# A change to a kernel

A Trainium2 kernel in raw Bass. Each change is traced through the code before it is run; then its result is given, and at the end why.

## The inputs

From the reference program:

~~~python
D_MODEL = 1024
BATCH = 1
SEQ = 256
DEPTH = 1
CTX_LEN = 256
GRID_W = 64
EPS = 1e-6
N_MOD = 6
GDN_HEADS = 8
GDN_HEAD_DIM = 128
GDN_WIDTH = GDN_HEADS * GDN_HEAD_DIM
GDN_CHUNK = 64
CONV_SIZE = 3
GLA_HEADS = 4
GLA_KEY_DIM = D_MODEL // 2
GLA_VALUE_DIM = D_MODEL
GLA_DK = GLA_KEY_DIM // GLA_HEADS
GLA_DV = GLA_VALUE_DIM // GLA_HEADS
GLA_GATE_RANK = 16
GLA_GATE_NORMALIZER = 16.0
GLA_CHUNK = 64
N_EXPERTS = 32
TOP_K = 4
D_EXPERT = D_MODEL
SWIGLU_LIMIT = 7.0
SWIGLU_ALPHA = 1.702
MOE_BLOCK = 128
IN_SPLITS = (GDN_WIDTH, GDN_WIDTH, GDN_WIDTH, GDN_WIDTH, 2 * GDN_HEADS, 2 * GDN_HEADS,
             GLA_KEY_DIM, GLA_KEY_DIM, GLA_VALUE_DIM, GLA_VALUE_DIM, 2 * GLA_GATE_RANK, 2 * D_MODEL)
D_IN = 4 * GDN_WIDTH + 4 * GDN_HEADS + 2 * GLA_KEY_DIM + 2 * GLA_VALUE_DIM + 2 * GLA_GATE_RANK + 2 * D_MODEL
F32 = jnp.float32
_first_inputs = first_inputs
_narrow_inputs = first_inputs
DEPTH_2 = 2
N_META = 16
A_HEAD_DIM = 64
A_W = D_MODEL // 2
IDX_HEADS = 8
def setup_inputs(seed=0):
    out = dict(first_inputs(seed))
    for name, value in second_inputs(seed + 1).items():
        if name != "x":
            out[name + "_2"] = value
    return out
def setup_inputs(seed=0):
    import zlib
    import numpy as np
    out = dict(_drawn_inputs(seed))
    spreads = {}
    factors = {'diff_lambda_2': 4.054}
    for name, (base, spread) in spreads.items():
        noise = np.random.default_rng([zlib.crc32(name.encode()), seed]).standard_normal(out[name].shape)
        drawn = base * np.exp(spread * noise) if base else spread * noise
        out[name] = jnp.asarray(drawn.astype(out[name].dtype))
    for name, factor in factors.items():
        out[name] = (out[name] * factor).astype(out[name].dtype)
    return out
~~~

## The kernel

This version passes the check below. Parts that the changes do not touch are left out, as marked.

~~~python
import contextlib
import math
import concourse.bass as bass
import numpy as np
from concourse import mybir
from concourse.alu_op_type import AluOpType as ALU
F32 = mybir.dt.float32
FR = mybir.dt.float32r
U32 = mybir.dt.uint32
ACT = mybir.ActivationFunctionType
AX = mybir.AxisListType
P = 128
D = 1024
KT = D // P
CTX, LAT = 256, 256
TOK = CTX + LAT
EPS = 1e-6
C = 64
NT = TOK // P
GDN_H, GLA_H = 8, 4
LEVELS = 7
# ... lines 22 to 38 left out
K_ID, K_ONE, K_BLK = 0, 128, 256
# ... lines 40 to 48 left out
K_N = K_QUAD + Q
HP = P // 2
# ... lines 51 to 84 left out
        for lv in range(LEVELS - 1):
# ... lines 86 to 93 left out
    cs = np.stack([np.tile(np.cos(ang), (4, 1)), np.tile(np.sin(ang), (4, 1))], 1).astype(np.float32)
# ... lines 95 to 123 left out
def stage(nc, names, held=()):
    with contextlib.ExitStack() as ctx:
        sems = [ctx.enter_context(nc.semaphore(n)) for n in names.split()]
# ... lines 127 to 131 left out
            def _(dve):
                for s in every[0::4]:
                    dve.sem_clear(s)
            @block.scalar
            def _(act):
                for s in every[1::4]:
                    act.sem_clear(s)
            @block.tensor
            def _(pe):
                for s in every[2::4]:
                    pe.sem_clear(s)
            @block.sync
            def _(sp):
                for s in every[3::4]:
                    sp.sem_clear(s)
# ... lines 147 to 149 left out
        def _(dve):
            for s in sems[0::4]:
                dve.sem_clear(s)
        @block.scalar
        def _(act):
            for s in sems[1::4]:
                act.sem_clear(s)
        @block.tensor
        def _(pe):
            for s in sems[2::4]:
                pe.sem_clear(s)
        @block.sync
        def _(sp):
            for s in sems[3::4]:
                sp.sem_clear(s)
def rsqrt_stage(nc, tag, ps, src, tiles, n, width, ones, sq, rinv, mean_of, eps=EPS):
    with stage(nc, f"{tag}_sq {tag}_sum {tag}_var {tag}_std {tag}_inv") as (block, squared, summed, var, std, inv):
        @block.vector
        def _(dve):
            for k in range(tiles):
                dve.tensor_tensor(sq[:, k, :n], src(k), src(k), ALU.mult).then_inc(squared, 1)
            dve.wait_ge(summed, 1)
            dve.tensor_scalar(rinv, ps[:, :n], 1.0 / mean_of, eps, ALU.mult, ALU.add).then_inc(var, 1)
            dve.wait_ge(std, 1)
            dve.reciprocal(rinv, rinv).then_inc(inv, 1)
        @block.tensor
        def _(pe):
            for k in range(tiles):
                pe.wait_ge(squared, k + 1)
                ins = pe.matmul(ps[:, :n], ones, sq[:, k, :n], start=(k == 0), stop=(k == tiles - 1))
            ins.then_inc(summed, 1)
        @block.scalar
        def _(act):
            act.wait_ge(var, 1)
            act.activation(rinv, rinv, ACT.Sqrt).then_inc(std, 1)
def both_types(ctx, nc, name, shape):
    with nc.sbuf_tensor(name, shape, F32) as plain:
        pass
    return plain, ctx.enter_context(nc.sbuf_tensor(f"{name}_r", shape, FR))
class Split:
    def __init__(self, raw, lo, hi, xs):
        self.raw, self.lo, self.hi, self.xs = raw, lo, hi, xs
    @classmethod
    def alloc(cls, ctx, nc, name, n):
        raw, lo = both_types(ctx, nc, f"{name}_raw", [P, KT, 8 * P])
        hi = ctx.enter_context(nc.sbuf_tensor(f"{name}_hi", [P, RING_HI, 8 * P], FR))
        xs = ctx.enter_context(nc.sbuf_tensor(f"{name}_xs", [P, RING_HI, 2, n], FR))
        return cls(raw, lo, [hi[:, i, :] for i in range(RING_HI)], xs)
def split_project(nc, tag, ps, buf, wview, blocks, tiles, rhs, n, evac):
    cols = tiles * P
    raw, lo, hi, xs = buf.raw, buf.lo, buf.hi, buf.xs
    loads = " ".join(f"{tag}_load{k}" for k in range(KT))
    with stage(nc, f"{tag}_used {tag}_mm {tag}_out {tag}_hi {tag}_lo {loads}") as (block, used, done, taken, his, los, *loaded):
        @block.sync
        def _(sp):
            with sp.Fori(0, blocks) as b:
                for k in range(KT):
                    sp.wait_ge(used, b * KT + (k + 1))
                    sp.dma_start(raw[:, k, :cols], wview(b, k)).then_inc(loaded[k], 16)
        @block.scalar
        def _(act):
            with act.Fori(0, blocks) as b:
                for k in range(KT):
                    act.wait_ge(loaded[k], b * 16 + 16)
                    act.wait_ge(used, b * KT + (k + 1 + KT - RING_HI))
                    act.activation(xs[:, k % RING_HI, 0, :n], rhs(b, k), ACT.Copy).then_inc(his, 1)
                    act.activation(hi[k % RING_HI][:, :cols], raw[:, k, :cols], ACT.Copy).then_inc(his, 1)
        @block.tensor
        def _(pe):
            pe.sem_inc(used, KT)
            with pe.Fori(0, blocks) as b:
                for k in range(KT):
                    pe.wait_ge(los, b * 2 * KT + 2 * (k + 1))
                    x_hi, x_lo = xs[:, k % RING_HI, 0, :n], xs[:, k % RING_HI, 1, :n]
                    for m in range(tiles):
                        w_hi = hi[k % RING_HI][:, m * P:(m + 1) * P]
                        w_lo = lo[:, k, m * P:(m + 1) * P]
                        if k == 0:
                            pe.wait_ge(taken, b * tiles + (m + 1))
                        pe.matmul(ps[m][:, :n], w_hi, x_hi, start=(k == 0), stop=False)
                        pe.matmul(ps[m][:, :n], w_hi, x_lo, start=False, stop=False)
                        ins = pe.matmul(ps[m][:, :n], w_lo, x_hi, start=False, stop=(k == KT - 1))
                        if k == KT - 1:
                            ins.then_inc(done, 1)
                    if k < KT - 1:
                        ins.then_inc(used, 1)
                pe.wait_ge(done, b * tiles + tiles)
                pe.sem_inc(used, 1)
        @block.vector
        def _(dve):
            def rest(b, k):
                dve.wait_ge(his, b * 2 * KT + 2 * (k + 1))
                dve.tensor_tensor(xs[:, k % RING_HI, 1, :n], rhs(b, k), xs[:, k % RING_HI, 0, :n].bitcast(F32),
                                  ALU.subtract).then_inc(los, 1)
                dve.tensor_tensor(lo[:, k, :cols], raw[:, k, :cols], hi[k % RING_HI][:, :cols].bitcast(F32),
                                  ALU.subtract).then_inc(los, 1)
            def take(b):
                for m in range(tiles):
                    dve.wait_ge(done, b * tiles + (m + 1))
                    evac(dve, ps[m], m, b).then_inc(taken, 1)
            dve.sem_inc(taken, tiles)
            for k in range(AHEAD):
                rest(0, k)
            if blocks > 1:
                with dve.Fori(0, blocks - 1) as b:
                    for k in range(AHEAD, KT):
                        rest(b, k)
                    for k in range(AHEAD):
                        rest(b + 1, k)
                    take(b)
            for k in range(AHEAD, KT):
                rest(blocks - 1, k)
            take(blocks - 1)
RING_HI = 4
# ... lines 264 to 266 left out
def build(nc, a, out):
    with contextlib.ExitStack() as ctx:
        def sb(name, shape, c=ctx, dt=F32):
            return c.enter_context(nc.sbuf_tensor(name, shape, dt))
        ps = Banks(ctx.enter_context(nc.psum_tensor("banks", [P, 8, 512], F32)))
        con = sb("con", [P, K_N])
        vec = sb("vec", [P, 8 * P])
        xT = sb("xT", [P, KT, LAT])
        modT = sb("modT", [P, 48, 2])
        metaT = sb("metaT", [P, KT, META])
        cs = sb("cs", [P, KT, 2])
        rows_stored = ctx.enter_context(nc.semaphore("bias_rows_stored"))
        wba_in = ctx.enter_context(nc.semaphore("wba_in"))
        lr_in = ctx.enter_context(nc.semaphore("lr_in"))
        head0_in = ctx.enter_context(nc.semaphore("gla_w0"))
        ident, ones = con[:, K_ID:K_ID + P], con[:, K_ONE:K_ONE + P]
        ring = ctx.enter_context(contextlib.ExitStack())
        with contextlib.ExitStack() as mix:
            hT, hT_lo = both_types(mix, nc, "hT", [P, KT, TOK])
            wba = sb("wba", [P, KT, 32], mix)
            wg = sb("wg", [3 * 16, GLA_H * P], mix)
            with nc.sbuf_tensor("lrT", [3 * 16, TOK], F32) as lrT:
                pass
            spare = sb("mg_spare", [P, TOK], mix, FR)
            yaT = sb("yaT", [P, GDN_H, LAT], mix)
            with contextlib.ExitStack() as early:
                first = First(early, nc, hT_lo)
# ... lines 294 to 300 stand in the diff
        ring.close()
        second(nc, a, ps, con, vec, xT, metaT, rows_stored, ident, ones, out)
class First:
    def __init__(self, ctx, nc, hT_lo):
        def sb(name, shape, dt=F32):
            return ctx.enter_context(nc.sbuf_tensor(name, shape, dt))
        self.gcon = sb("gcon", [P, G_N])
        self.rowc = sb("rowc", [P, 2, 2 * GDN_H])
        with nc.sbuf_tensor("hot2", [32, 2 * T2], F32) as self.hot, nc.sbuf_tensor("rel2", [32, 12], F32) as self.rel:
            pass
        self.XT = sb("XT", [P, 2, 3 * P])
        with nc.sbuf_tensor("meta_tok", [META, D], F32) as self.meta:
            pass
        self.X = sb("X", [P, 2, NT, P])
        with nc.sbuf_tensor("tokens", [P, NT, D], F32) as self.tokens:
            pass
        self.hT_hi, self.hT_lo = sb("hT_hi", [P, KT, TOK], FR), hT_lo
        with nc.sbuf_tensor("lw0", [P, KT, 6 * P], F32) as self.head0:
            pass
        self.w_raw, self.w_lo = both_types(ctx, nc, "gdn_w", [P, 4, KT, P])
        self.w_hi = sb("gdn_w_hi", [P, W_HI, KT, P], FR)
        self.w_ready = ctx.enter_context(nc.semaphore("ba_w"))
        self.hot_in = ctx.enter_context(nc.semaphore("ba_hot"))
        self.loaded = [ctx.enter_context(nc.semaphore(f"gdn_w{n}")) for n in range(4)]
# ... lines 325 to 327 left out
W_HI = 3
def prepare(nc, a, ps, con, vec, xT, modT, cs, hT, wba, wba_in, first, ident, ones):
    with contextlib.ExitStack() as ctx:
        def sb(name, shape):
            return ctx.enter_context(nc.sbuf_tensor(name, shape, F32))
# ... lines 333 to 335 left out
        sq = hT
# ... lines 337 to 362 left out
        mod_in = [ctx.enter_context(nc.semaphore(f"mod_in{k}")) for k in range(KT)]
        def quarter(g):
            return slice(g * Q, (g + 1) * Q)
# ... lines 366 to 371 left out
            def _(sp):
                sp.dma_start(con[:, :], a["k_con"]).then_inc(con_in, 16)
                sp.dma_start(tokens[:, 0:2, :], a["ctx"].rearrange("a (t p) d -> p (a t) d", p=P)).then_inc(tok_in, 16)
                sp.dma_start(tokens[:, 2:4, :], a["x"].rearrange("a (t p) d -> p (a t) d", p=P)).then_inc(tok_in, 16)
                for k in range(KT):
                    sp.dma_start(ring[:, k, :], a["w_mod"][0][k * P:(k + 1) * P, 0:4 * 512]).then_inc(mod_in[k], 16)
                sp.dma_start(wba[:, :, :], a["w_in"][0, :, COL_BETA:COL_BETA + 32].rearrange("(k p) n -> p k n", p=P)).then_inc(wba_in, 16)
                for n in range(4):
                    first.load(sp, a, 0, n)
                for d, (al, dt) in enumerate((("a_log_f", "dt_bias_f"), ("a_log_b", "dt_bias_b"))):
                    for n, x in enumerate((al, dt)):
                        sp.dma_start(first.rowc[:, n, d * GDN_H:(d + 1) * GDN_H], a[x].broadcast_to([P, GDN_H])).then_inc(first.w_ready, 16)
                sp.dma_start(first.gcon[:, :], a["k_gdn"]).then_inc(first.w_ready, 16)
                sp.dma_start(first.hot[:, :], a["k_hot"]).then_inc(first.hot_in, 16)
                sp.dma_start(first.rel[:, :], a["rel_bias_2"]).then_inc(first.hot_in, 16)
                sp.dma_start(first.meta[:, :], a["meta_2"]).then_inc(first.hot_in, 16)
            @block.gpsimd
            def _(pool):
                pool.memset(pairs[:, :, :], 0.0).then_inc(latent, 1)
                pool.wait_ge(tok_v, KT)
                pool.tensor_copy(xT[:, :, :], allT[:, :, CTX:TOK]).then_inc(latent, 1)
# ... lines 393 to 488 left out
def gdn(nc, a, ps, con, vec, hT, yaT, metaT, wba, wba_in, wg, lrT, lr_in, head0_in, first, rows_stored, ident, ones):
    w_in = a["w_in"]
    H = GDN_H
    with contextlib.ExitStack() as ctx:
        def sb(name, shape):
            return ctx.enter_context(nc.sbuf_tensor(name, shape, F32))
        def sems(names):
            return [ctx.enter_context(nc.semaphore(f"gdn_{n}")) for n in names.split()]
# ... lines 497 to 516 left out
        qT = sb("qT", [P, LAT])
# ... lines 518 to 532 left out
        gcon, hot, rel, meta, rowc, loaded, XT, X = first.gcon, first.hot, first.rel, first.meta, first.rowc, first.loaded, first.XT, first.X
        w_raw, w_lo, w_hi, hT_hi, hT_lo = first.w_raw, first.w_lo, first.w_hi, first.hT_hi, first.hT_lo
# ... lines 535 to 557 left out
        def rows_of(g):
            return slice(g * HP, (g + 1) * HP)
        TILES = [(t, g, b) for t in range(2) for g, b in ((0, 0), (1, 1), (0, 1), (1, 0))]
        eye = gcon[:, G_EYE:G_EYE + HP].unsqueeze(1).broadcast_to([P, NT, HP])
        (k_mm, v_mm, q_mm, z_mm, k_tr, q_tr, v_tr, kT_mm, qT_mm, gram_mm, qk_mm, m_tr, x_mm, up_mm, w_mm, u_mm,
         ws_mm, su_mm, o_mm, f_tr) = sems(
            "k_mm v_mm q_mm z_mm k_tr q_tr v_tr kT_mm qT_mm gram_mm qk_mm m_tr x_mm up_mm w_mm u_mm ws_mm su_mm o_mm f_tr")
        (k_in, v_in, q_in, z_in, silu_k, silu_v, silu_q, silu_z, dec_ex, attd_ex, eg_ex, x_sb, w_sb, squared, std,
         v_sb, kT_sb, qT_sb, o_sb) = sems(
            "k_in v_in q_in z_in silu_k silu_v silu_q silu_z dec_ex attd_ex eg_ex x_sb w_sb squared std v_sb kT_sb qT_sb o_sb")
        (conv, m_v, tt_v, var_v, rin_v, k_v, q_v, on_v, vn_v, s_v, att_v, qg_v, y_v) = sems(
# ... lines 569 to 575 stand in the diff
        part = kT
        def quarter(g):
            return slice(g * Q, (g + 1) * Q)
        NL = LEVELS - 1
        K_AT = ((0, 1), (2, 3), (4,), (5,), (6,), (7,))
        def w_round(act, h, n):
            u = 4 * h + n
            act.wait_ge(loaded[n], 16 * (h + 1))
            if u >= W_HI:
                act.wait_ge((k_mm, v_mm, q_mm, z_mm)[(u - W_HI) % 4], (u - W_HI) // 4 + 1)
            act.activation(w_hi[:, u % W_HI, :, :], w_raw[:, n, :, :], ACT.Copy).then_inc(w_hi_a, 1)
        def w_rest(dve, h, n):
            u = 4 * h + n
            dve.wait_ge(w_hi_a, u + 1)
            dve.tensor_tensor(w_lo[:, n, :, :], w_raw[:, n, :, :], w_hi[:, u % W_HI, :, :], ALU.subtract).then_inc(w_lo_v, 1)
        def project(pe, h, n, out, lo, ks):
            u = 4 * h + n
            for k in ks:
# ... lines 594 to 597 left out
                hi = w_hi[:, u % W_HI, k, :]
# ... lines 599 to 678 left out
        with nc.Block(no_gpsimd_drain=True) as block:
# ... lines 680 to 814 left out
            def _(sp):
                gates_sp(sp)
                for h in range(2, H):
                    for n, used in enumerate((k_mm, v_mm, q_mm, z_mm)):
                        sp.wait_ge(used, h)
                        first.load(sp, a, h, n)
                    i = 2 * (h - 2)
                    sp.wait_ge(brow_v, 2)
                    sp.dma_start(a["bias_rows"][:, i:i + 2, :].rearrange("p h s -> h p s"),
                                 brow[i:i + 2, :].unsqueeze(1).broadcast_to([2, P, 2 * T2])).then_inc(rows_stored, 16)
                sp.wait_ge(z_mm, H)
                load_head0(sp, w_in, first.head0, head0_in)
                sp.wait_ge(rows_stored, 16 * (H - 2))
            @block.tensor
            def _(pe):
# ... lines 830 to 845 left out
                for s in range(-1, H + 1):
                    if s == 0:
                        pe.wait_ge(brow_v, 3)
                    if live(s):
# ... lines 850 to 858 left out
                        for lv in range(1, LEVELS):
# ... lines 860 to 891 left out
                            for d in range(2):
                                pe.wait_ge(x_sb, 2 * NL * s + 2 * (lv - 1) + d + 1)
                                if last:
                                    for t in range(NT):
                                        at0 = (t // 2 + 1) * P + d * HP
# ... lines 897 to 899 left out
                                else:
                                    for t, g, b in TILES:
                                        at0 = t * (P + HP) + HP + g * HP
# ... lines 903 to 906 left out
                    if live(s + 2) and not live(s):
                        pe.wait_ge(z_in, s + 2)
                        project(pe, s + 2, 0, ps[6][:, :], 0, range(KT)).then_inc(k_mm, 1)
                    if live(s):
                        for d in range(2):
                            pe.wait_ge(tt_v, 2 * LEVELS * s + 2 * NL + d + 1)
# ... lines 913 to 919 left out
                                ins = pe.matmul(ps[2 + d][:, t * P:(t + 1) * P], Tt[:, d, t, :], vb[:, d, t, :],
                                                start=(t == 0), stop=True, skip_group_check=True)
# ... lines 922 to 930 stand in the diff
                            pe.wait_ge(ready, s + 2)
                            if n == 2 and live(s) and live(s + 2):
                                pe.wait_ge(row_act, 2 * (s + 2) + 2)
                            for t in range(lo, NT):
                                ins = pe.transpose(ps[b][:, (t - lo) * P:(t - lo + 1) * P], acc[:, n, t * P:(t + 1) * P], ident)
# ... lines 936 to 938 left out
                    for i in range(KT):
                        if live(s + 2):
                            ins = project(pe, s + 2, 1, ps[6][:, :], 0, (i,))
                            if i == KT - 1:
                                ins.then_inc(v_mm, 1)
# ... lines 944 to 1085 left out
            def _(dve):
# ... lines 1087 to 1090 left out
                for s in range(-1, H + 1):
                    if live(s):
                        for lv in range(LEVELS):
# ... lines 1094 to 1106 left out
                            if lv == 0:
# ... lines 1108 to 1111 left out
                                for d in range(2):
                                    dve.tensor_tensor(att[:, d, :, :], tiled(ps[7][:, LAT:TOK], 2), attd[:, d, :, :],
# ... lines 1114 to 1116 left out
                                for d in range(2):
                                    dve.tensor_tensor(qg[:, d, :], qT[:, :], eg[:, d, :], ALU.mult).then_inc(qg_v, 1)
                            if live(s + 1):
# ... lines 1120 to 1129 stand in the diff
                    def new_rows(i):
                        if live(s):
                            for d in range(2):
# ... lines 1133 to 1242 left out
                        pool.tensor_tensor(kd[:, d, :, :], ktok[:, :, :], over(EREST, d, h), ALU.mult).then_inc(kd_p, 1)
        clear_all(nc, (k_mm, v_mm, q_mm, z_mm, k_tr, q_tr, v_tr, kT_mm, qT_mm, gram_mm, qk_mm, m_tr, x_mm, up_mm, w_mm, u_mm,
                       ws_mm, su_mm, o_mm, f_tr, k_in, v_in, q_in, z_in, silu_k, silu_v, silu_q, silu_z, dec_ex, attd_ex, eg_ex,
# ... lines 1246 to 1295 stand in the diff
                sp.dma_start(wh[h % 2][:, :, at0:at0 + width], w_in[0, :, h * width + col:(h + 1) * width + col]
                             .rearrange("(k p) n -> p k n", p=P)).then_inc(loaded[h % 2], 16)
        steps = [[(0, 0), (0, 1), (1, 0), (1, 1), (2, 0), (2, 1), (3, 0), (3, 1)],
                 [(1, 1), (1, 0), (0, 1), (0, 0), (3, 1), (3, 0), (2, 1), (2, 0)]]
# ... lines 1300 to 1330 stand in the diff
                                pe.wait_ge(silu_a, 2 * (h - 1) + d + 1)
# ... lines 1332 to 1365 stand in the diff
                        for t in range(NT):
                            ins = pe.transpose(ps[d][:, t * P:(t + 1) * P],
                                               e4[:, d, 2 * t:2 * t + 2, :].rearrange("p c i -> p (c i)"), ident)
                        ins.then_inc(tr_mm, 1)
                    for d in range(2):
                        for t in range(2):
                            ins = pe.matmul(ps[2 + d][:, t * P:(t + 1) * P],
                                            e2[:, d, 2 * t:2 * t + 2, :].rearrange("p c i -> p (c i)"),
                                            e1[:, d, 2 * t:2 * t + 2, :].rearrange("p c i -> p (c i)"), start=True, stop=True)
                        ins.then_inc(gram_mm, 1)
                def turned(h):
                    pe.wait_ge(n_v, h + 1)
                    for t in range(2):
                        for e in range(2):
                            ins = pe.transpose(ps[4][:, e * LAT + t * P:e * LAT + (t + 1) * P], otok[:, t, e * P:(e + 1) * P], ident)
# ... lines 1381 to 1397 left out
                for h in range(GLA_H):
                    for i in range(8):
                        for d in range(2):
                            t, half = steps[d][i]
# ... lines 1402 to 1411 left out
                        if i >= 4:
                            places = []
                            for d in range(2):
                                t, half = steps[d][i]
# ... lines 1416 to 1427 left out
                        if h + 1 < GLA_H:
                            project(h + 1, i)
                        elif i == 0:
                            late_sum()
                        elif i == 3:
# ... lines 1433 to 1435 left out
                    if h + 1 < GLA_H:
                        inside(h + 1)
                        project(h + 1, 8)
                turned(GLA_H - 1)
            @block.vector
# ... lines 1441 to 1449 stand in the diff
                        else:
                            dve.wait_ge(mod_v, n)
                            dve.scalar_tensor_tensor(mod_sum[:, g, :], w, scale, mod_sum[:, g, :], ALU.mult, ALU.add).then_inc(mod_v, 1)
                def decay(h, part):
                    if part == 0:
                        for d in range(2):
# ... lines 1456 to 1458 left out
                            c = V_GLAB + d * GLA_H + h
                            dve.tensor_scalar(z[:, d, :], ps[6 + d][:, :], vec[:, c:c + 1], None, ALU.add).then_inc(z_v, 1)
                    elif part == 1:
                        dve.wait_ge(z_v, 2 * h + 2)
                        dve.scalar_tensor_tensor(lns[:, :, :], z[:, :, :], -1.0, z[:, :, :], ALU.mult, ALU.min).then_inc(lns_v, 1)
# ... lines 1464 to 1537 left out
                def state(h, i):
                    for d in range(2):
                        t, half = steps[d][i]
# ... lines 1541 to 1556 left out
                def norm(h, part):
# ... lines 1558 to 1563 left out
                    elif part == 1:
                        dve.wait_ge(sq_a, h + 1)
                        dve.tensor_scalar(oinv[:, :], osum[:, :], 1.0 / DV, EPS, ALU.mult, ALU.add).then_inc(var_v, 1)
                    elif part == 2:
                        dve.wait_ge(std_a, h + 1)
                        dve.reciprocal(oinv[:, :], oinv[:, :]).then_inc(inv_v, 1)
                        dve.wait_ge(inv_v, h + 1)
                        dve.tensor_tensor(otok[:, :, :], otok[:, :, :], oinv[:, :].unsqueeze(2).broadcast_to([P, 2, DV]),
                                          ALU.mult).then_inc(n_v, 1)
                    else:
                        dve.wait_ge(turn_mm, h + 1)
                        dve.wait_ge(silu_a, 2 * h + 2)
                        for e in range(2):
# ... lines 1577 to 1582 stand in the diff
                dve.memset(keep[:, :].rearrange("p (c i) -> p c i", i=C)[:, :, 0:1], 0.0)
                for part in range(8):
                    decay(0, part)
                for h in range(GLA_H):
                    for i in range(8):
                        if i < 7:
                            state(h, i)
                        if h and i == 0:
                            norm(h - 1, 0)
                        if h and 1 <= i < 4:
# ... lines 1593 to 1603 stand in the diff
                                              vec[:, V_BMOD + 2 * KT:V_BMOD + 6 * KT].rearrange("p (n g m) -> p n g m", n=2, g=4), ALU.add)
                for part in range(4):
                    norm(GLA_H - 1, part)
            @block.scalar
            def _(act):
                def root(h):
                    act.wait_ge(o_v, 2 * h + 2)
                    for t in range(2):
                        ins = act.activation(sq[:, t, :], otok[:, t, :], ACT.Square, accum_out=osum[:, t:t + 1])
# ... lines 1613 to 1618 stand in the diff
                    act.wait_ge(lns_v, h + 1)
# ... lines 1620 to 1638 stand in the diff
        self.w_gu, self.w_down = a["w_gu"][0], a["w_down"][0]
        self.raw = [ctx.enter_context(nc.sbuf_tensor(f"moe_raw{u}", [P, 16 * P], F32, side="right")) for u in range(EARLY_UNITS)]
        self.wr = ctx.enter_context(nc.sbuf_tensor("wr", [P, KT, E_N], F32, side="right"))
        self.br = ctx.enter_context(nc.sbuf_tensor("br", [P, E_N], F32, side="right"))
        self.wr_in = ctx.enter_context(nc.semaphore("r_w"))
        self.loaded = [ctx.enter_context(nc.semaphore(f"unit_in{u}")) for u in range(UNITS)]
    def load(self, sp, n):
        ph, e, q = self.order[n]
        if ph == "d":
            sp.dma_start(self.raw[n % UNITS][:, :].rearrange("p (k n) -> p k n", k=2),
                         self.w_down[e, q * 2 * P:(q + 1) * 2 * P, :].rearrange("(k p) n -> p k n", p=P)).then_inc(self.loaded[n % UNITS], 16)
        else:
            sp.dma_start(self.raw[n % UNITS][:, :], self.w_gu[e, q * P:(q + 1) * P, :]).then_inc(self.loaded[n % UNITS], 16)
def merge(nc, a, ps, hT, yaT, ybT, xT, modT, spare, units):
    W, RING, HIS = 4 * P, 12, 8
# ... lines 1654 to 1659 left out
    with contextlib.ExitStack() as ctx:
        def sb(name, shape, dt=F32):
            return ctx.enter_context(nc.sbuf_tensor(name, shape, dt))
        raw, rest = zip(*(both_types(ctx, nc, f"mg_raw{u}", [P, W]) for u in range(RING)))
        hi = [sb(f"mg_hi{u}", [P, W], FR) for u in range(HIS - 1)] + [spare]
# ... lines 1665 to 1678 left out
            def _(sp):
                for n, (ph, h, k) in enumerate(U):
                    if n >= RING:
                        sp.wait_ge(used, n - RING + 1)
                    w = {"gate": a["w_in"][0][:, COL_GATE:], "outa": a["w_out_a"][0], "outb": a["w_out_b"][0], "outm": a["w_out"][0]}[ph]
                    sp.dma_start(raw[n % RING][:, :], w[k * P:(k + 1) * P, h * W:(h + 1) * W]).then_inc(loaded[n % RING], 16)
                sp.dma_start(units.wr[:, :, :], a["w_router"][0].rearrange("(k p) n -> p k n", p=P)).then_inc(units.wr_in, 16)
                sp.dma_start(units.br[:, :], a["b_router"].broadcast_to([P, E_N])).then_inc(units.wr_in, 16)
                for n in range(EARLY_UNITS):
                    units.load(sp, n)
# ... lines 1689 to 1811 left out
UNITS, OVER_UNITS, LATE_UNITS, EARLY_UNITS = 18, 12, 3, 6
# ... lines 1813 to 1823 left out
def experts(nc, a, ps, con, vec, xT, modT, ident, ones, units):
    RMAX = LAT // SLOTS
    NJ = RMAX * E_N
    order, raw, loaded = units.order, units.raw, units.loaded
    place = {unit: n for n, unit in enumerate(order)}
    w_gu, w_down = a["w_gu"][0], a["w_down"][0]
    with contextlib.ExitStack() as ctx:
        def sb(name, shape, dt=F32):
            return ctx.enter_context(nc.sbuf_tensor(name, shape, dt))
# ... lines 1833 to 1838 left out
        with contextlib.ExitStack() as early:
            def tmp(name, shape, dt=F32):
                return early.enter_context(nc.sbuf_tensor(name, shape, dt))
# ... lines 1842 to 1911 left out
        with stage(nc, names, held=[*loaded, wr_in]) as (block, hot, gath, x_out, used, gu_out, turned, t_free, glu, clip,
                                               sig, act_ready, slots, s_out, y_out, bd_in,
                                               r_squared, norm_sum, r_var, r_std, h_ready, l_sum, l_sb, logits, h_tok, exps, ranks, h_act,
                                               gate_t, on_dve, scat, o_hot, o_gath, o_x_out,
                                               o_used, o_gu_out, o_turned, o_t_free, o_glu, o_sig, o_act_ready,
                                               o_gcol, o_gt_mm, o_gt_out, o_y_out, o_sc_mm, o_added, o_act_v, o_squared, o_summed, o_var, o_settled, out_act,
# ... lines 1918 to 2262 left out
            def _(sp):
                sp.dma_start(bd, a["b_down"][0]).then_inc(bd_in, 16)
                for n in range(EARLY_UNITS, UNITS - LATE_UNITS):
                    units.load(sp, n)
                sp.wait_ge(on_dve, marks["end"])
                for n in range(UNITS - LATE_UNITS, UNITS):
                    units.load(sp, n)
                for n in range(UNITS, len(order)):
                    sp.wait_ge(used, n - UNITS + 1)
                    units.load(sp, n)
                some = flag_of(sp)
                sp.wait_ge(res, KT)
                further_sp(sp, some)
# ... lines 2276 to 2432 left out
    first = l < DEPTH2 - 1
# ... lines 2434 to 2437 left out
    t, br, _, ms = group
# ... lines 2439 to 2449 left out
    rest = [(2, s) for s in range(8, IX_STEPS)]
# ... lines 2451 to 2488 left out
    part = table([(l, i, h) for l in range(DEPTH2) for i, g in enumerate(GR[l]) for h in range(len(passes(g)))])
# ... lines 2490 to 2516 left out
        def sb(name, shape, dt=F32, c=ctx):
            return c.enter_context(nc.sbuf_tensor(name, shape, dt))
        hT = sb("h2", [P, KT, T2])
        big = sb("big2", [P, 4 * KT, T2])
        cat = sb("cat", [P, KT, T2])
        cs = sb("cs2", [P, 2, T2])
# ... lines 2523 to 2527 left out
        raw, rest = zip(*(both_types(ctx, nc, f"w2_raw{u}", [P, UNIT2]) for u in range(RING2)))
        hi = [sb(f"w2_hi{u}", [P, UNIT2], FR) for u in range(HI2)]
# ... lines 2530 to 2533 left out
        at0 = sb("ret_at0", [META, 4, T2])
# ... lines 2535 to 2562 left out
        sq, fin = big[:, 0:KT, 0:LAT], big[:, KT:2 * KT, 0:LAT]
# ... lines 2564 to 3526 left out
~~~

## The check

Each version is built for the chip and then run in the instruction-level simulator with its race detector on. The run must end, and the outputs must be finite and agree with the reference within bounds. A version can fail by a data race, a semaphore race, a deadlock, NaN or inf, wrong values, a read of memory that it has not written, or a refusal by the build. The simulator fills memory that was never written with NaN and refuses most reads of bytes that still belong to an earlier tile.

## Change 1, to the kernel above

~~~diff
--- before.py
+++ after.py
@@ -294,7 +294,7 @@
                 prepare(nc, a, ps, con, vec, xT, modT, cs, hT, wba, wba_in, first, ident, ones)
                 gdn(nc, a, ps, con, vec, hT, yaT, metaT, wba, wba_in, wg, lrT, lr_in, head0_in, first, rows_stored, ident, ones)
             ybT = sb("ybT", [P, KT, LAT], mix)
-            gla(nc, a, ps, con, vec, hT, ybT, modT, cs, wg, lrT, lr_in, first.head0, head0_in, ident, ones)
+            gla(nc, a, ps, con, vec, hT, ybT, modT, cs, wg, lrT, lr_in, first, head0_in, ident, ones)
             units = Units(ring, nc, a)
             merge(nc, a, ps, hT, yaT, ybT, xT, modT, spare, units)
         experts(nc, a, ps, con, vec, xT, modT, ident, ones, units)
@@ -569,7 +569,7 @@
             "conv m_v tt_v var_v rin_v k_v q_v on_v vn_v s_v att_v qg_v y_v")
         (dec_p, attd_p, inc_p, eye_p, vb_p, kbg_p, kd_p, diag_a) = sems("dec_p attd_p inc_p eye_p vb_p kbg_p kd_p diag_a")
         w_hi_a, w_lo_v, h_hi_a, h_lo_v = sems("w_hi_a w_lo_v h_hi_a h_lo_v")
-        h_back, lr_sum, lr_sb, lr_mm = sems("h_back lr_sum lr_sb lr_mm")
+        lr_sum, lr_sb, lr_mm = sems("lr_sum lr_sb lr_mm")
         c = Count(None, conv)
         def live(h):
             return 0 <= h < H
@@ -922,9 +922,10 @@
                             ins.then_inc(u_mm, 1)
                     if s == H - 1:
                         pe.wait_ge(lr_in, 48)
-                        pe.wait_ge(h_back, KT)
                         for k in range(KT):
-                            ins = pe.matmul(ps[4][quarter(k % 4), :], wba[:, k, :], hT[:, k, :], start=(k < 4), stop=(k >= 4))
+                            pe.matmul(ps[4][quarter(k % 4), :], wba[:, k, :], hT_hi[:, k, :].bitcast(F32), start=(k < 4), stop=False)
+                        for k in range(KT):
+                            ins = pe.matmul(ps[4][quarter(k % 4), :], wba[:, k, :], hT_lo[:, k, :].bitcast(F32), start=False, stop=(k >= 4))
                         ins.then_inc(lr_sum, 1)
                     if live(s + 1):
                         for n, b, tr, ready, lo in ((0, 4, k_tr, silu_k, 0), (2, 7, q_tr, silu_q, 2), (1, 5, v_tr, silu_v, 0)):
@@ -1120,10 +1121,6 @@
                                 taps(dve, c, s + 1, shares[lv], shares[lv + 1])
                             if lv == NL and live(s + 2):
                                 w_rest(dve, s + 2, 1)
-                            if s == H - 1:
-                                dve.wait_ge(z_mm, H)
-                                for k in ((lv,) if lv < LEVELS - 1 else range(lv, KT)):
-                                    dve.tensor_tensor(hT[:, k, :], hT_lo[:, k, :], hT_hi[:, k, :], ALU.add).then_inc(h_back, 1)
                     elif s < 0:
                         for n in range(1, 3):
                             w_rest(dve, 1, n)
@@ -1246,50 +1243,53 @@
                        x_sb, w_sb, squared, std, v_sb, kT_sb, qT_sb, o_sb, conv, m_v, tt_v, var_v, rin_v, k_v, q_v, on_v,
                        vn_v, s_v, att_v, qg_v, y_v, dec_p, attd_p, inc_p, eye_p, vb_p, kbg_p, kd_p, diag_a, *loaded, w_hi_a, w_lo_v, h_hi_a, h_lo_v,
                        ba_sum, ba_sb, mm, on_act, on_dve, zeroed, rows, row_act, bias_mm, brow_v, w_ready, hot_in,
-                       h_back, lr_sum, lr_sb, lr_mm))
+                       lr_sum, lr_sb, lr_mm))
 CONV_OPS = 3 * 9 + 2 * 3
 def load_head0(sp, w_in, w, head0_in):
     for at0, width, col in ((0, P, COL_GQ), (P, P, COL_GK), (2 * P, 2 * P, COL_GV), (4 * P, 2 * P, COL_RB)):
         sp.dma_start(w[:, :, at0:at0 + width], w_in[0, :, col:col + width].rearrange("(k p) n -> p k n", p=P)).then_inc(head0_in, 16)
-def gla(nc, a, ps, con, vec, hT, ybT, modT, cs, wg, lrT, lr_in, head0, head0_in, ident, ones):
+def gla(nc, a, ps, con, vec, hT, ybT, modT, cs, wg, lrT, lr_in, first, head0_in, ident, ones):
     w_in = a["w_in"]
     NC = TOK // C
     LC = CTX // C
     DV = 2 * P
     with contextlib.ExitStack() as ctx:
-        def sb(name, shape):
-            return ctx.enter_context(nc.sbuf_tensor(name, shape, F32))
+        def sb(name, shape, dt=F32):
+            return ctx.enter_context(nc.sbuf_tensor(name, shape, dt))
+        qT = sb("lqT", [P, LAT])
+        tot = sb("ltot", [P, NC])
+        gl = sb("lgl", [P, 2, 2, NC])
+        sb("lpad", [P, 480 - LAT - 5 * NC])
+        sb("hT_hi_held", [P, KT, TOK], FR)
+        w0_lo = sb("lw0_lo", [P, KT, 6 * P], FR)
+        w1_raw, w1_lo = both_types(ctx, nc, "wh1", [P, KT, 6 * P])
+        wh, wh_lo = [first.head0, w1_raw], [w0_lo, w1_lo]
+        hT_hi, hT_lo = first.hT_hi, first.hT_lo
+        w_hi = sb("lw_hi", [P, 2, KT, 2 * P], FR)
         z = sb("lz", [P, 2, TOK])
         lns = sb("lns", [P, 2, TOK])
         cum = sb("cum", [P, 2, NC, C])
         keep = sb("keep", [P, TOK])
         kT = sb("lkT", [P, TOK])
-        qT = sb("lqT", [P, LAT])
-        tot = sb("ltot", [P, NC])
-        gl = sb("lgl", [P, 2, 2, NC])
-        sb("lpad", [P, 224 - 5 * NC])
-        sb("lw0_held", [P, KT, 6 * P])
-        wh = [head0, sb("wh1", [P, KT, 6 * P])]
+        e1, e2 = (z[:, d, :].rearrange("p (d c i) -> p d c i", d=2, i=C) for d in range(2))
+        e4 = lns[:, :, :].rearrange("p d (c i) -> p d c i", i=C)
         v = sb("lv", [P, 2, NT, DV])
         rb = sb("rb", [P, 2, 2, LAT])
-        e1 = sb("le1", [P, 2, LC, C])
-        e2 = sb("le2", [P, 2, LC, C])
         e3 = sb("le3", [P, 2, 2, LC, C])
-        e4 = sb("le4", [P, 2, NC, C])
         kd = sb("lkd", [P, 2, NT, P])
         att = sb("latt", [P, 2, 2, P])
         S = sb("lS", [P, 2, DV])
         otok = sb("lotok", [P, 2, DV])
-        sq = sb("lsq", [P, 2, DV])
+        sq = ps[5][:, :].rearrange("p (t n) -> p t n", t=2)
         osum = sb("losum", [P, 2])
         oinv = sb("loinv", [P, 2])
         loaded = [head0_in, ctx.enter_context(nc.semaphore("gla_w1"))]
-        mod_ring = sb("mod_ring", [P, 3, KT // 2, 512])
+        mod_ring = sb("mod_ring", [P, 3, 2, 512])
         mod_sum = sb("mod_sum", [P, 8, 512])
         mod_in = [ctx.enter_context(nc.semaphore(f"mod_late{p}")) for p in range(3)]
         def load_mod(sp, u):
-            g, half = 4 + u // 2, u % 2
-            sp.dma_start(mod_ring[:, u % 3], a["w_mod"][0][half * 4 * P:(half + 1) * 4 * P, g * 512:(g + 1) * 512]
+            g, part = 4 + u // 4, u % 4
+            sp.dma_start(mod_ring[:, u % 3], a["w_mod"][0][part * 2 * P:(part + 1) * 2 * P, g * 512:(g + 1) * 512]
                          .rearrange("(k p) n -> p k n", p=P)).then_inc(mod_in[u % 3], 16)
         def load_head(sp, h):
             for at0, width, col in ((0, P, COL_GQ), (P, P, COL_GK), (2 * P, DV, COL_GV), (4 * P, DV, COL_RB)):
@@ -1300,31 +1300,46 @@
         with stage(nc, "gla_gate_mm gla_q_mm gla_k_mm gla_v_mm gla_rb_mm gla_gram_mm gla_tr_mm gla_up0 gla_up1 gla_o_mm gla_turn_mm "
                        "gla_z_v gla_lns_v gla_zm_v gla_q_v gla_one_v gla_k_v gla_dz_v gla_z16_v gla_scan_v gla_tot_v gla_rev_v "
                        "gla_cum_v gla_vv gla_diff_v gla_e_v gla_kd_v gla_att_v gla_s0 gla_s1 gla_o_v gla_sq_a gla_var_v gla_inv_v "
-                       "gla_n_v gla_y_v gla_exp_a gla_ln_a gla_ex_a gla_silu_a gla_std_a gla_mod_v gla_mod_mm gla_mod_sb gla_kept", held=loaded + mod_in + [lr_in]) as \
+                       "gla_n_v gla_y_v gla_exp_a gla_ln_a gla_ex_a gla_silu_a gla_std_a gla_mod_v gla_mod_mm gla_mod_sb gla_kept gla_hi_a gla_lo_v gla_lo_p", held=loaded + mod_in + [lr_in]) as \
                 (block, gate_mm, q_mm, k_mm, v_mm, rb_mm, gram_mm, tr_mm, up0, up1, o_mm, turn_mm,
                  z_v, lns_v, zm_v, q_v, one_v, k_v, dz_v, z16_v, scan_v, tot_v, rev_v,
                  cum_v, v_v, diff_v, e_v, kd_v, att_v, s0, s1, o_v, sq_a, var_v, inv_v,
-                 n_v, y_v, exp_a, ln_a, ex_a, silu_a, std_a, mod_v, mod_mm, mod_sb, kept):
+                 n_v, y_v, exp_a, ln_a, ex_a, silu_a, std_a, mod_v, mod_mm, mod_sb, kept, hi_a, lo_v, lo_p):
             ups, ss = (up0, up1), (s0, s1)
             @block.sync
             def _(sp):
                 def late(*units):
                     for u in units:
-                        sp.wait_ge(mod_v, KT // 2 * (u - 2))
+                        sp.wait_ge(mod_v, 2 * (u - 2))
                         load_mod(sp, u)
                 for u in range(3):
                     load_mod(sp, u)
                 load_head(sp, 1)
-                late(3, 4, 5)
+                late(*range(3, 11))
                 for h in range(GLA_H - 2):
                     sp.wait_ge(rb_mm, 2 * h + 2)
                     load_head(sp, h + 2)
-                    late(*range(6 + 4 * h, 10 + 4 * h))
-                late(14, 15)
+                    late(*range(11 + 8 * h, 19 + 8 * h))
+                late(*range(27, 32))
             @block.tensor
             def _(pe):
+                def split_in(u, k):
+                    if k % 4 == 0:
+                        pe.wait_ge(hi_a, 2 * u + k // 4 + 1)
+                        if u == 0:
+                            pe.wait_ge(lo_v, k // 4 + 1)
+                        else:
+                            pe.wait_ge(lo_p, 2 * (u - 1) + k // 4 + 1)
+                def columns(out, h, j, at0, lo):
+                    u = 3 * h + j
+                    for k in range(KT):
+                        split_in(u, k)
+                        hi, rest = w_hi[:, u % 2, k, at0:at0 + P], wh_lo[h % 2][:, k, j * DV + at0:j * DV + at0 + P]
+                        pe.matmul(out, hi, hT_hi[:, k, lo:], start=(k == 0), stop=False)
+                        pe.matmul(out, hi, hT_lo[:, k, lo:], start=False, stop=False)
+                        ins = pe.matmul(out, rest, hT_hi[:, k, lo:], start=False, stop=(k == KT - 1))
+                    return ins
                 def project(h, part):
-                    w = wh[h % 2]
                     if part == 0:
                         for d in range(2):
                             if h:
@@ -1332,34 +1347,30 @@
                             pe.matmul(ps[6 + d][:, :], wg[32 * d:32 * d + 16, h * P:(h + 1) * P], lrT[32 * d:32 * d + 16, :],
                                       start=True, stop=True).then_inc(gate_mm, 1)
                     elif part == 1:
-                        pe.wait_ge(loaded[h % 2], 64 * (h // 2 + 1))
                         pe.wait_ge(z_v, 2 * h + 1)
-                        for k in range(KT):
-                            ins = pe.matmul(ps[6][:, 0:LAT], w[:, k, 0:P], hT[:, k, CTX:], start=(k == 0), stop=(k == KT - 1))
-                        ins.then_inc(q_mm, 1)
+                        columns(ps[6][:, 0:LAT], h, 0, 0, CTX).then_inc(q_mm, 1)
                     elif part == 2:
                         pe.wait_ge(z_v, 2 * h + 2)
-                        for k in range(KT):
-                            ins = pe.matmul(ps[7][:, :], w[:, k, P:2 * P], hT[:, k, :], start=(k == 0), stop=(k == KT - 1))
-                        ins.then_inc(k_mm, 1)
+                        columns(ps[7][:, :], h, 0, P, 0).then_inc(k_mm, 1)
                     elif part < 7:
                         t = part - 3
                         if t == 0:
                             pe.wait_ge(q_v, h + 1)
                         if t == 2:
                             pe.wait_ge(k_v, h + 1)
+                        u, out = 3 * h + 1, ps[6 + t // 2][:, t % 2 * DV:(t % 2 + 1) * DV]
                         for k in range(KT):
-                            ins = pe.matmul(ps[6 + t // 2][:, t % 2 * DV:(t % 2 + 1) * DV], hT[:, k, t * P:(t + 1) * P],
-                                            w[:, k, 2 * P:4 * P], start=(k == 0), stop=(k == KT - 1))
+                            split_in(u, k)
+                            hi, rest = w_hi[:, u % 2, k, :], wh_lo[h % 2][:, k, DV:2 * DV]
+                            pe.matmul(out, hT_hi[:, k, t * P:(t + 1) * P], hi, start=(k == 0), stop=False)
+                            pe.matmul(out, hT_hi[:, k, t * P:(t + 1) * P], rest, start=False, stop=False)
+                            ins = pe.matmul(out, hT_lo[:, k, t * P:(t + 1) * P], hi, start=False, stop=(k == KT - 1))
                         if t % 2:
                             ins.then_inc(v_mm, 1)
                     else:
                         e = part - 7
                         pe.wait_ge(v_v, 2 * h + e + 1)
-                        for k in range(KT):
-                            ins = pe.matmul(ps[6 + e][:, 0:LAT], w[:, k, (4 + e) * P:(5 + e) * P], hT[:, k, CTX:],
-                                            start=(k == 0), stop=(k == KT - 1))
-                        ins.then_inc(rb_mm, 1)
+                        columns(ps[6 + e][:, 0:LAT], h, 2, e * P, CTX).then_inc(rb_mm, 1)
                 def inside(h):
                     for d in range(2):
                         pe.wait_ge(e_v, 8 * h + 4 * d + 3)
@@ -1441,9 +1452,9 @@
             def _(dve):
                 def late_mod(g):
                     for k in range(KT):
-                        n, u = KT * g + k, 2 * g + k // 4
-                        w, scale = mod_ring[:, u % 3, k % 4, :], cs[:, k, 0:1]
-                        if k % 4 == 0:
+                        n, u = KT * g + k, 4 * g + k // 2
+                        w, scale = mod_ring[:, u % 3, k % 2, :], cs[:, k, 0:1]
+                        if k % 2 == 0:
                             dve.wait_ge(mod_in[u % 3], u // 3 * 16 + 16)
                         if k == 0:
                             dve.tensor_scalar(mod_sum[:, g, :], w, scale, None, ALU.mult).then_inc(mod_v, 1)
@@ -1577,6 +1588,10 @@
                             ins = dve.scalar_tensor_tensor(ybT[:, 2 * h + e, :], ps[4][:, e * LAT:(e + 1) * LAT],
                                                            vec[:, V_GLAN + e:V_GLAN + e + 1], rb[:, h % 2, e, :], ALU.mult, ALU.mult)
                         ins.then_inc(y_v, 1)
+                for f in range(2):
+                    dve.wait_ge(hi_a, f + 1)
+                    dve.tensor_tensor(w0_lo[:, 4 * f:4 * f + 4, 0:DV], wh[0][:, 4 * f:4 * f + 4, 0:DV],
+                                      w_hi[:, 0, 4 * f:4 * f + 4, :].bitcast(F32), ALU.subtract).then_inc(lo_v, 1)
                 dve.memset(att[:, :, :, :], 0.0)
                 dve.memset(keep[:, :], 1.0).then_inc(kept, 1)
                 dve.wait_ge(kept, 1)
@@ -1593,11 +1608,15 @@
                             norm(h - 1, i)
                         if h + 1 < GLA_H:
                             decay(h + 1, i)
-                        elif i == 1:
+                        if h + 1 == GLA_H:
+                            if i == 0:
+                                dve.wait_ge(rb_mm, 2 * GLA_H)
+                            dve.tensor_tensor(hT[:, i, CTX:], hT_lo[:, i, CTX:].bitcast(F32), hT_hi[:, i, CTX:].bitcast(F32), ALU.add)
+                        if h + 1 == GLA_H and i == 1:
                             dve.wait_ge(mod_mm, 1)
                             for n in range(2):
                                 dve.tensor_copy(mod_ring[:, 0, n, :], ps[6 + n][:, :]).then_inc(mod_sb, 1)
-                        elif i == 4:
+                        if h + 1 == GLA_H and i == 4:
                             dve.wait_ge(mod_mm, 2)
                             dve.tensor_tensor(modT[:, 2 * KT:6 * KT, 0].rearrange("p (n g m) -> p n g m", n=2, g=4),
                                               ps[6][:, 0:32].rearrange("p (n m g) -> p n g m", n=2, m=4),
@@ -1613,6 +1632,22 @@
                     ins.then_inc(sq_a, 1)
                     act.wait_ge(var_v, h + 1)
                     act.activation(oinv[:, :], oinv[:, :], ACT.Sqrt).then_inc(std_a, 1)
+                def round_up(u):
+                    h, j = u // 3, u % 3
+                    if j == 0:
+                        act.wait_ge(loaded[h % 2], 64 * (h // 2 + 1))
+                        if h:
+                            act.wait_ge(v_mm, 2 * h)
+                    elif j == 1:
+                        if h:
+                            act.wait_ge(rb_mm, 2 * h)
+                    else:
+                        act.wait_ge(k_mm, h + 1)
+                    for f in range(2):
+                        act.activation(w_hi[:, u % 2, 4 * f:4 * f + 4, :], wh[h % 2][:, 4 * f:4 * f + 4, j * DV:(j + 1) * DV],
+                                       ACT.Copy).then_inc(hi_a, 1)
+                round_up(0)
+                round_up(1)
                 for h in range(GLA_H):
                     if h >= 2:
                         root(h - 2)
@@ -1620,19 +1655,32 @@
                     act.activation(lns[:, :, :], lns[:, :, :], ACT.Exp).then_inc(exp_a, 1)
                     act.wait_ge(one_v, h + 1)
                     act.activation(lns[:, :, :], lns[:, :, :], ACT.Ln).then_inc(ln_a, 1)
+                    round_up(3 * h + 2)
                     for d in range(2):
                         act.wait_ge(diff_v, 8 * h + 4 * d + 4)
                         for x in (e1, e2, e4):
                             act.activation(x[:, d, :, :], x[:, d, :, :], ACT.Exp).then_inc(ex_a, 1)
                         act.activation(e3[:, h % 2, d, :, :], cum[:, d, LC:, :], ACT.Exp).then_inc(ex_a, 1)
                         act.activation(gl[:, h % 2, d, :], gl[:, h % 2, d, :], ACT.Exp).then_inc(ex_a, 1)
+                    if h + 1 < GLA_H:
+                        round_up(3 * h + 3)
                     for e in range(2):
                         act.wait_ge(rb_mm, 2 * h + e + 1)
                         if h >= 2:
                             act.wait_ge(y_v, h - 1)
                         act.activation(rb[:, h % 2, e, :], ps[6 + e][:, 0:LAT], ACT.Silu).then_inc(silu_a, 1)
+                    if h + 1 < GLA_H:
+                        round_up(3 * h + 4)
                 for h in range(GLA_H - 2, GLA_H):
                     root(h)
+            @block.gpsimd
+            def _(pool):
+                for u in range(1, 3 * GLA_H):
+                    for f in range(2):
+                        ks, cols = slice(4 * f, 4 * f + 4), slice(u % 3 * DV, (u % 3 + 1) * DV)
+                        pool.wait_ge(hi_a, 2 * u + f + 1)
+                        pool.tensor_tensor(wh_lo[u // 3 % 2][:, ks, cols], wh[u // 3 % 2][:, ks, cols],
+                                           w_hi[:, u % 2, ks, :].bitcast(F32), ALU.subtract).then_inc(lo_p, 1)
 class Units:
     def __init__(self, ctx, nc, a):
         self.order = stream_order()
~~~

### Trace

1. Hunks, in order.
- build: passes `first` to `gla` instead of `first.head0`.
- gdn: drops `h_back` (its wait, eight adds, sem). The low-rank sum into `ps[4]` becomes 16 matmuls over `hT_hi` and `hT_lo`.
- gla allocation: holds `hT_hi`, adds in-place `lo` weights and `w_hi` (2 slots), puts `e1`,`e2` on `z`, `e4` on `lns`, `sq` on `ps[5]`, and cuts `mod_ring` to 2 rows a slot.
- stage: adds `hi_a`, `lo_v`, `lo_p`.
- sync: 32 mod units instead of 16.
- PE: projections become three products.
- DVE: `lo` of unit 0, and `hT` rebuilt in the last head.
- ACT: `round_up`. Pool: `lo` of units 1 to 11.

2. Is the held address right? Old float offsets after `early`'s base: ybT 2048, then 1024·3 + 512·2 + 256 + 8 + 32 + (224-40) = 4576, so `lw0_held` sat at 6624. `lw0` follows `hT_hi` (8·512 = 4096), so `hT_hi` starts at 2528. New: 2048 + 256 + 8 + 32 + (480-256-40 = 184) = 2528. The held tensor ends at 6624, where `w0_lo` covers `head0` exactly. The addresses agree.

3. Does `hT_hi` survive, and does `hT_lo`? `hT` and `hT_lo` share bytes through `both_types`; formerly the DVE adds turned those bytes into `hT`. With the adds gone they stay the low part. `load_head0` writes only from 6624 up, so it misses `hT_hi`.

4. Low-rank sum without `h_back`. PE's own projections already read `hT_hi` and `hT_lo`, so their data has been waited for. Each quadrant k%4 gets start at k<4, then only start=False; the last is k≥4 of the second loop. PSUM zero regions are bank × quadrant, as the Trainium skill's PSUM page states, so four open groups do not clear each other. The lost wait also ordered DVE work up to lv 6, but PE has just waited `tt_v` 2*LEVELS*s+2*NL+2, an increment from that level. Earlier `ps[4]` readers lie in omitted lines; the printed waits show no lost edge.

5. Rounding slots, u%2. u=2 overwrites u=0 after `k_mm` 1; u=3 overwrites u=1 after `v_mm` 2; u=4 overwrites u=2 after `rb_mm` 2; u=5 overwrites u=3 after `k_mm` 2; u=6 after `v_mm` 4; u=11 overwrites u=9 after `k_mm` 4. Each count is the last PE use of the old unit. Pool's or DVE's read of the old slot is older still, since PE waited `lo_p` or `lo_v` before that use.

6. Counts. ACT increments `hi_a` twice a unit, so unit u half f is 2u+f+1, as both PE and Pool wait. Pool begins at u=1: PE waits 2(u-1)+k//4+1, giving 1 and 2 for u=1 and 21, 22 for u=11. Each semaphore has one producer. Pool's operands are all SBUF, and its half is written only after ACT has read that half.

7. Columns: j·256 gives q,k / v / rb, and `load_head` places q at 0, k at 128, v at 256, rb at 512. `columns` uses at0 0, P, e·P. Correct.

8. Does reloading hit live weights? Head 2 enters `wh[0]` after `rb_mm` 2, head 3 enters `wh[1]` after `rb_mm` 4; the last PE reads of `lo` precede those. ACT waits 64, 64, 128, 128 on `head0_in`/`gla_w1` alternately: matched.

9. Deadlock? Start: ACT round 0 and 1 need only head 0's load; DVE's `lo_v` needs round 0; PE part 1 needs `lo_v` and `z_v`. Round 2 needs `k_mm` 1, which needs z_v 2. Middle: DVE in h=1 at i=1 waits `sq_a` 1 from `root(0)`, which ACT reaches after rounds 6 and 7; those need `loaded[0]` 128, `v_mm` 4, `rb_mm` 4, all from work of h=0. The load needs `mod_v` 16. Last: round 11 follows head 3's Ln and `k_mm` 4, before PE part 7 needs it. DVE's `rb_mm` 8 comes from PE's `project(3, 8)`, ahead of PE's h=3 loop. No cycle shows.

10. Mod units: slot u%3 last held u-3, consumed at mod_v 2(u-3)+2 = 2(u-2): matched. Groups run 3..10, 11..18, 19..26, 27..31. Before the rb waits the thresholds are 16, 32, 48, which suits two groups a head. The calls of `late_mod` are omitted; a schedule needing group 2 inside head 0 could hang, but the printed lines do not show one.

11. `e1`,`e2` on `z`: head h+1's `z` write reads `ps[6+d]`, filled by the gate matmul, which PE issues after `inside(h)`. The skill's TensorE page says matmuls start and complete in program order, so gram and transpose reads of `e1`,`e2`,`e4` are over by then; `lns` follows `z_v`. Within one head, `z`'s last read must come before the first diff write: both are DVE's, in omitted lines. Shapes 512 = 2·4·64 and 2·8·64 fit.

12. `sq` on `ps[5]`: 2·256 fp32 is one bank, and ScalarE may write fp32 to PSUM. Printed gla lines use banks 0 to 4, 6 and 7; the `o` and `up` outputs are omitted, so bank 5's freedom cannot be confirmed here.

13. `hT` rebuild: `rb_mm` 8 means every projection of head 3 finished, so PE has no read of `hT_lo` left. The add is elementwise in place, i=0..7 covers all KT. Only columns CTX: are restored; merge's reads are omitted, but `yaT`, `ybT` and `xT` are LAT wide.

14. Space, floats: the sum of the sizes up to gla's end moves from 38372 to 40932, up 10 KiB. Under it lie vec 1024, xT 2048, modT 96, metaT 128, cs 16 and mix 7424, plus K_N. With K_N about 416 that is 52084·4 = 208336 B, against about 212,800 usable. K_N's parts are omitted; it would have to exceed about 1530 to overflow.

15. No printed line yields a fault. The riskiest access is the in-place `hT` write over `hT_lo`, closed by `dve.wait_ge(rb_mm, 2 * GLA_H)`. Residual risk is in the omitted lines: bank 5, the order of `z` reads, and space. The forecast is a pass.

Verdict before the run: it passes the check (chance of passing: 77 in 100).

### Result

The version passed the check. It also gave the right result on a Trainium2 chip.

## Why change 1 passed

A near version read memory that it had not written, or went out of bounds:

~~~text
RuntimeError: Attempt to read data for sbuf tensor hT (id: 12) accessed memory that's potentially conflicting with
  - hT_r (line 188, 
~~~

From that version to this one:

~~~diff
--- before.py
+++ after.py
@@ -926,5 +926,5 @@
                             pe.matmul(ps[4][quarter(k % 4), :], wba[:, k, :], hT_hi[:, k, :].bitcast(F32), start=(k < 4), stop=False)
                         for k in range(KT):
-                            ins = pe.matmul(ps[4][quarter(k % 4), :], wba[:, k, :], hT[:, k, :], start=False, stop=(k >= 4))
+                            ins = pe.matmul(ps[4][quarter(k % 4), :], wba[:, k, :], hT_lo[:, k, :].bitcast(F32), start=False, stop=(k >= 4))
                         ins.then_inc(lr_sum, 1)
                     if live(s + 1):
~~~

The place that could most easily have broken is the second loop of the low-rank sum in `ps[4]`. `both_types` gives `hT` and `hT_r` (passed on as `hT_lo`) the same bytes. In the kernel before the change, the DVE line `dve.tensor_tensor(hT[:, k, :], hT_lo[:, k, :], hT_hi[:, k, :], ALU.add)` wrote those bytes under the name `hT`, and `pe.wait_ge(h_back, KT)` ordered the PE read behind it.

The change deletes both, so the bytes still belong to `hT_r` when PE sums them. This version reads them as `hT_lo[:, k, :].bitcast(F32)`, under the writer's name. The near version differs in that line alone: it read `hT[:, k, :]`. Its message says that reading `hT` "accessed memory that's potentially conflicting with" `hT_r`, which names the pair. The deciding rule, that the simulator refuses most reads under one tensor's name of bytes last written under another's, comes from the check and the message. Both names address the same bytes, so a chip would likely read the same values; the near version on a chip is not run.

Later `dve.tensor_tensor(hT[:, i, CTX:], ...)` writes `hT` by name again, after `dve.wait_ge(rb_mm, 2 * GLA_H)`, when the projections have finished with `hT_lo`.

The trace in hindsight. The forecast was right. Steps 3, 4 and 13 carried it: they saw the shared bytes, the lost wait and the guarded rebuild. None asked under which name the bytes are read, which is what the near version failed on.

Step 10 has one false part: "Before the rb waits the thresholds are 16, 32, 48". The loop over `GLA_H - 2` has two rb waits, preceded by 16 and 32; 48 comes after the second, and the last threshold is 58. The other sums, 6624, 40932 and 208336 B among them, recount.

Doubts about bank 5, the reads of `z`, and space rested on left-out lines and a guessed `K_N`; the passing run, right on the chip too, found no fault there.

To carry over. When a change removes the write that gave aliased bytes one tensor's name, check that every remaining read before the next such write uses the name they were last written under, with a bitcast where the type differs.
